# A change to a kernel

A Trainium2 kernel in Tile for eight cores. Each change is traced through the code before it is run; then its result is given, and at the end why.

## The inputs

From the reference program:

~~~python
D_MODEL = 1024
BATCH = 1
SEQ = 512
DEPTH = 2
GRID_W = 64
CTX_LEN = 256
CONV_W = 1024
CONV_K = 3
N_HEADS = 8
N_KV_HEADS = 2
HEAD_DIM = 128
GROUP = N_HEADS // N_KV_HEADS
Q_BLOCK = 128
ROPE_THETA = 10000.0
ROPE_AXIS_DIM = HEAD_DIM // 2
ROPE_PAIRS = ROPE_AXIS_DIM // 2
ATTN_SCALE = HEAD_DIM ** -0.5
GLA_HEADS = 4
GLA_DK = D_MODEL // 2
GLA_DV = D_MODEL
GLA_DKH = GLA_DK // GLA_HEADS
GLA_DVH = GLA_DV // GLA_HEADS
GLA_RANK = 16
GLA_TAU = 16.0
GLA_CHUNK = 64
N_BRANCH = 3
EPS = 1e-6
IN_SPLITS = (CONV_W, CONV_W, CONV_W, CONV_W,
             N_HEADS * HEAD_DIM, N_KV_HEADS * HEAD_DIM, N_KV_HEADS * HEAD_DIM,
             N_HEADS * HEAD_DIM,
             GLA_DK, GLA_DK, GLA_DV, GLA_RANK, GLA_RANK, GLA_DV,
             N_BRANCH * D_MODEL)
IN_WIDTH = sum(IN_SPLITS)
kernel_name = "hybrid_conv_gqa_gla_prefix_dit"
_drawn_inputs = setup_float32
def setup_float32(seed: int = 0) -> dict:
    key = jax.random.key(0)
    ks = jax.random.split(key, 24)
    n = jax.random.normal
    f32 = jnp.float32
    return {
        "x": n(ks[0], (BATCH, SEQ, D_MODEL), f32),
        "c": n(ks[1], (BATCH, D_MODEL), f32),
        "ctx": n(ks[2], (BATCH, CTX_LEN, D_MODEL), f32),
        "c_ctx": n(ks[3], (D_MODEL,), f32),
        "w_ada": n(ks[4], (DEPTH, D_MODEL, 3 * D_MODEL), f32) * D_MODEL ** -0.5,
        "b_ada": 0.02 * n(ks[5], (DEPTH, 3 * D_MODEL), f32),
        "g_pre": 1.0 + 0.02 * n(ks[6], (DEPTH, D_MODEL), f32),
        "g_post": 1.0 + 0.02 * n(ks[7], (DEPTH, D_MODEL), f32),
        "w_in": n(ks[8], (DEPTH, D_MODEL, IN_WIDTH), f32) * D_MODEL ** -0.5,
        "conv_w": n(ks[9], (DEPTH, CONV_K, CONV_W), f32) * CONV_K ** -0.5,
        "q_norm_g": 1.0 + 0.02 * n(ks[10], (DEPTH, HEAD_DIM), f32),
        "k_norm_g": 1.0 + 0.02 * n(ks[11], (DEPTH, HEAD_DIM), f32),
        "w_decay_fwd": n(ks[12], (DEPTH, GLA_RANK, GLA_DK), f32) * GLA_RANK ** -0.5,
        "b_decay_fwd": 0.01 * n(ks[13], (DEPTH, GLA_DK), f32),
        "w_decay_bwd": n(ks[14], (DEPTH, GLA_RANK, GLA_DK), f32) * GLA_RANK ** -0.5,
        "b_decay_bwd": 0.01 * n(ks[15], (DEPTH, GLA_DK), f32),
        "gla_norm_g": 1.0 + 0.02 * n(ks[16], (DEPTH, GLA_DVH), f32),
        "w_br_conv": n(ks[17], (DEPTH, CONV_W, D_MODEL), f32) * CONV_W ** -0.5,
        "w_br_attn": n(ks[18], (DEPTH, N_HEADS * HEAD_DIM, D_MODEL), f32) * (N_HEADS * HEAD_DIM) ** -0.5,
        "w_br_gla": n(ks[19], (DEPTH, GLA_DV, D_MODEL), f32) * GLA_DV ** -0.5,
        "b_gate": 0.02 * n(ks[20], (DEPTH, N_BRANCH * D_MODEL), f32),
        "w_out": n(ks[21], (DEPTH, D_MODEL, D_MODEL), f32) * D_MODEL ** -0.5,
    }
def setup_float32(seed=0):
    import zlib
    import numpy as np
    out = dict(_drawn_inputs(seed))
    spreads = {}
    factors = {'g_post': 3.634,
     'q_norm_g': 8.0,
     'k_norm_g': 8.0,
     'b_decay_fwd': 8.0,
     'b_decay_bwd': 8.0,
     'gla_norm_g': 8.0,
     'b_gate': 8.0}
    for name, (base, spread) in spreads.items():
        noise = np.random.default_rng([zlib.crc32(name.encode()), seed]).standard_normal(out[name].shape)
        drawn = base * np.exp(spread * noise) if base else spread * noise
        out[name] = __import__('jax').numpy.asarray(drawn.astype(out[name].dtype))
    for name, factor in factors.items():
        out[name] = (out[name] * factor).astype(out[name].dtype)
    return out
def setup_inputs():
    return {k: jnp.asarray(v).astype(jnp.bfloat16) for k, v in setup_float32(0).items()}
~~~

## The kernel

This version passes the check below. Parts that the changes do not touch are left out, as marked.

~~~python
import numpy as np
import ml_dtypes
from concourse import mybir
import concourse.bass as bass
from concourse.kernels.custom_comms.mesh import tile_mesh_allgather_device, tile_mesh_alltoall_device
BF = mybir.dt.bfloat16
F32 = mybir.dt.float32
ALU = mybir.AluOpType
ACT = mybir.ActivationFunctionType
RG = [list(range(8))]
EPS = 1e-6
W8 = ("core_a", "core_b", "hbm")
def input_shard_spec():
    return {"w_ada": (None, None, W8), "b_ada": (None, W8), "conv_w": (None, None, W8)}
def _tables():
# ... lines 16 to 28 left out
    same = (s // 64) == (tt // 64)
# ... lines 30 to 32 left out
    hh = (s // 32 == np.arange(4)[None, :]) * 1.0
    mf = same * (sl <= tl) * 1.0
    mb = same * (sl >= tl) * 1.0
    cb = np.concatenate([np.eye(128), lf, lb, mf, mb, hh, np.ones((128, 128))], 1).astype(ml_dtypes.bfloat16)
    return cs_q, own, cb
def kernel(tc, ins, outs):
    nc = tc.nc
    V, S, G, T = nc.vector, nc.scalar, nc.gpsimd, nc.tensor
# ... lines 41 to 44 left out
    import contextlib
    st = contextlib.ExitStack()
    with st:
        cp = st.enter_context(tc.sbuf_pool(name="cp", bufs=1))
# ... lines 49 to 55 stand in the diff
        tp = st.enter_context(tc.sbuf_pool(name="tp", bufs=2))
        pb = st.enter_context(tc.psum_pool(name="pb", bufs=2))
        p1 = st.enter_context(tc.psum_pool(name="p1", bufs=4))
        SYNC = mybir.DependencyInfo(mybir.DependencyClass.Sync, mybir.DependencyReason.DATA)
        chain = []
        def ld(out, in_, after=None, depth=3):
# ... lines 62 to 64 left out
            if after is not None:
                tc.add_manual_dep(i.ins, after.ins.name, SYNC, reason="load after exchange")
            chain.append(i)
            return i
        def big():
            return pb.tile([128, 1024], F32, name="big", tag="big")
        def one(dt=F32):
            return p1.tile([128, 512 if dt == F32 else 1024], dt, name="one", tag="one")
        pid = nc.sync.partition_id()
        rowsc = cp.tile([16, 128], BF, name="rowsc")
        rows = cp.tile([64, 128], BF, name="rows")
        G.memset(rows[:], 0.0)
        cb = cp.tile([128, 128 * 5 + 4 + 128], BF, name="cb")
        xo = cp.tile([96, 1024], BF, name="xo")
        S.dma_start(out=rowsc[0:8, :], in_=ins["c"][0].rearrange("(k p) -> k p", p=128))
        S.dma_start(out=rowsc[8:16, :], in_=ins["c_ctx"][:].rearrange("(k p) -> k p", p=128))
        nc.sync.dma_start(out=cb[:], in_=cb_d[:, :])
        wada = {}
        def load_ada(l, n, **kw):
            wada[l] = cp.tile([128, 8, 384], BF, name="wada", tag="wada")
            v = ins["w_ada"][l].rearrange("(k p) n -> p k n", p=128)
# ... lines 86 to 94 stand in the diff
        ident = cb[:, 0:128]
        Lm = [cb[:, 128:256], cb[:, 256:384]]
        mask = [cb[:, 384:512], cb[:, 512:640]]
        H4 = cb[:, 640:644]
        ones = cb[:, 644:772]
        of32 = cp.tile([128, 128], F32, name="of32")
        V.memset(of32[:], 1.0)
        if32 = cp.tile([96, 96], F32, name="if32")
        V.tensor_copy(if32[:], cb[0:96, 0:96])
        nh = cp.tile([128, 1], F32, name="nh")
        V.memset(nh[:], -0.5)
        def wcols(l, col, n, **kw):
            t = w8.tile([128, 8, 128], BF, name="w128", tag="w128") if n == 128 else wp.tile([128, 8, n], BF, name=f"w_n{n}", tag=f"w_n{n}")
            v = ins["w_in"][l].rearrange("(k p) n -> p k n", p=128)
            if n == 512:
                for q in range(2):
                    ld(t[:, 4 * q:4 * q + 4, :], v[:, 4 * q:4 * q + 4, bass.ds(col, n)], **kw)
# ... lines 112 to 131 stand in the diff
                W[nm] = []
                for hf in range(2):
                    t = w1.tile([128, 4, 1024], BF, name="wbr", tag="wbr")
# ... lines 135 to 141 stand in the diff
        csq = cp.tile([128, 2, 512], F32, name="csq")
        cso = cp.tile([96, 2, 128], F32, name="cso")
        G.memset(wd[:], 0.0)
        pr = one(BF)
        T.transpose(pr[:, 0:16], rowsc[:, :], ident[0:16, 0:16])
        cc_ = cp.tile([128, 16], F32, name="cc_")
        V.tensor_copy(cc_[:], pr[:, 0:16])
        th = cp.tile([128, 16], F32, name="th")
        S.activation(th[:], cc_[:], ACT.Tanh, scale=0.5)
        sc = cp.tile([128, 16], F32, name="sc")
        V.scalar_tensor_tensor(sc[:], th[:], 1.0, cc_[:], ALU.add, ALU.mult)
        c4 = cp.tile([128, 8, 4], BF, name="c4")
        sv = sc[:].rearrange("p (s k) -> p k s", s=2)
        V.tensor_scalar(c4[:, :, 0:2], sv, 0.5, None, ALU.mult)
        V.scalar_tensor_tensor(c4[:, :, 2:4], sv, 0.5, c4[:, :, 0:2], ALU.mult, ALU.subtract)
        pr2 = one(BF)
        T.transpose(pr2[:, 0:64], rows[:, :], ident[0:64, 0:64])
        cols = cp.tile([128, 64], F32, name="cols")
        V.tensor_copy(cols[:], pr2[:, 0:64])
        def mods(l):
            ps = one()
            for i in range(3):
                for k in range(8):
                    T.matmul(ps[:, i * 4:i * 4 + 4], lhsT=wada[l][:, k, i * 128:(i + 1) * 128], rhs=c4[:, k, :], start=(k == 0), stop=(k == 7))
            m = cp.tile([128, 3, 2], F32, name=f"mod_own{l}")
            lo = cp.tile([128, 3, 2], F32, name=f"mod_lo{l}")
            pv = ps[:, 0:12].rearrange("p (i s) -> p i s", i=3)
# ... lines 169 to 175 stand in the diff
            A = cp.tile([128, 8, 2], F32, name=f"A{l}")
            SH = cp.tile([128, 8, 2], F32, name=f"SH{l}")
            GT = cp.tile([128, 8, 2], F32, name=f"GT{l}")
            gp = cols[:, 8 * l:8 + 8 * l].unsqueeze(2).to_broadcast([128, 8, 2])
# ... lines 180 to 196 stand in the diff
        nc.sync.dma_start(out=wb[:, :, 128:256], in_=ins["b_decay_bwd"][:, bass.ds((pid // 2) * 128, 128)].rearrange("(o l) c -> o l c", o=1))
# ... lines 198 to 203 stand in the diff
        V.memset(rows2[:], 0.0)
# ... lines 205 to 220 stand in the diff
            return pv
        def col_rms(src, n, eps, name):
            sq = b7.tile([128, 8, 96], BF, name="b7", tag="b7")
            S.activation(sq[:, :, 0:n], src, ACT.Square)
# ... lines 225 to 245 stand in the diff
            av = a[0:npart, 0:nb * 64]
            bv = b[0:npart, 0:nb * 64].rearrange("p (n x i) -> p n x i", x=2, i=32)
            sv_ = src.rearrange("p (n x i) -> p n x i", x=2, i=32)
            V.tensor_tensor(av, src, cosv, op=ALU.mult)
            for x_ in range(2):
                V.tensor_tensor(bv[:, :, x_, :], sv_[:, :, 1 - x_, :], sinv.rearrange("p (n x i) -> p n x i", x=2, i=32)[:, :, x_, :], op=ALU.mult)
            V.tensor_tensor(out, av, b[0:npart, 0:nb * 64], op=ALU.add)
        cols2 = cp.tile([128, 16], F32, name="cols2")
        pay = ap.tile([128, 8, 224], BF, name="pay", tag="pay")
        G.memset(pay[96:128, :, 96:224], 0.0)
        vm = ap.tile([128, 6, 2, 128], BF, name="vm", tag="vm")
        G.memset(vm[0:64, :, 1, :], 0.0)
# ... lines 258 to 313 stand in the diff
            segs = ((0, 64, 0),) if last else ((0, 64, 0), (64, 32, 512))
            def a2a(src, name, f):
                dst = ap.tile([128, 8, f], BF, name=name, tag=name[:2])
                tile_mesh_alltoall_device(tc, dst[:], src[:], replica_groups=RG, stream=name)
                return dst
            def silu2(w):
                ps = proj(w, not last)
                t = lg.tile([128, 768], BF, name="lg", tag="lg")
                S.activation(t[:, 0:NTOK], ps[:, 0:NTOK], ACT.Tanh, scale=0.5)
                V.scalar_tensor_tensor(t[:, 0:NTOK], t[:, 0:NTOK], 1.0, ps[:, 0:NTOK], ALU.add, ALU.mult)
                return t
# ... lines 325 to 336 stand in the diff
            def hblocks(i):
                if i < 4:
                    return [(j * 64, 64, 2 * i + j, 0) for j in range(2)]
                return [(j * 32, 32, 4 * (i - 4) + j, 64) for j in range(4)]
            qn = tr.tile([128, 768], F32, name="tr", tag="tr")
            vg = ap.tile([128, 6, 128], BF, name="vg", tag="vg")
            ssq = ap.tile([128, 6], F32, name="ssq", tag="ssq")
            for pr_ in range(3):
                ps = one()
                for j in range(2):
                    i = 2 * pr_ + j
                    wq = W["qv"] if i < ntile_q else W["qv"][:, :, 128:256]
# ... lines 349 to 355 stand in the diff
                    for j in range(2):
# ... lines 357 to 366 stand in the diff
            zs = []
            for (t0, nt_) in ((0, 2), (2, 2), (4, 2)):
                ps = one()
                for j in range(nt_):
                    i = t0 + j
                    blk = hblocks(i)
                    o = ps[:, j * 256:(j + 1) * 256]
                    T.matmul(o, lhsT=ones[0:1, :], rhs=wb[0:1, l, :], start=True, stop=False, skip_group_check=True)
                    for n, (p0, m, r_, tt0) in enumerate(blk):
                        T.matmul(ps[p0:p0 + m, j * 256:(j + 1) * 256], lhsT=rA[:, r_, tt0:tt0 + m], rhs=wd[:, l, :], start=False, stop=True, skip_group_check=True, tile_position=(0, p0))
                e = tr.tile([128, 512], F32, name="tr", tag="tr")
                w_ = nt_ * 256
                S.activation(e[:, 0:w_], ps[:, 0:w_], ACT.Abs)
                S.activation(e[:, 0:w_], e[:, 0:w_], ACT.Exp, scale=-1.0)
                zs.append((ps, e, t0, nt_, w_))
# ... lines 382 to 387 stand in the diff
                for i in range(6):
                    c0 = (8 + 4 * i if i < 4 else 4 * (i - 4)) if d == 0 else 4 * i
                    T.matmul(hv_[:, d, c0:c0 + 4], lhsT=la[:, i, d * 128:(d + 1) * 128], rhs=H4, start=True, stop=True)
            hs = tp.tile([128, 2, 24], F32, name="hs", tag="hs")
            V.tensor_copy(hs[:], hv_)
            gd = ap.tile([128, 2, 11], F32, name="gd", tag="gd")
            V.tensor_tensor(gd[:], hs[:, :, 1:23:2], hs[:, :, 2:24:2], op=ALU.add)
            S.activation(gd[:], gd[:], ACT.Exp, scale=1.0 / 16)
            q2, k2 = [], []
            CL = float(np.exp(40.0))
            for d in range(2):
                ps = big()
                for i in range(6):
                    T.matmul(ps[:, i * 128:(i + 1) * 128], lhsT=la[:, i, d * 128:(d + 1) * 128], rhs=Lm[d], start=True, stop=True)
                ex = tr.tile([128, 768], F32, name="tr", tag="tr")
                S.activation(ex[:], ps[:, 0:768], ACT.Exp, scale=-1.0 / 16)
                kk = ap.tile([128, 768], BF, name=f"k2_{d}", tag=f"k2_{d}")
                V.scalar_tensor_tensor(kk[:], ex[:], CL, gk[:], ALU.min, ALU.mult)
                ex2 = tr.tile([128, 768], F32, name="tr", tag="tr")
                S.activation(ex2[:, 0:NTOK], ps[:, 0:NTOK], ACT.Exp, scale=1.0 / 16)
                qq = ap.tile([128, 768], BF, name=f"q2_{d}", tag=f"q2_{d}")
# ... lines 409 to 414 stand in the diff
                V.tensor_copy(qr[:, 512:768], qn[:, 512:768])
            pqt = one(BF)
            for i in range(ntile_q):
                T.transpose(pqt[:, i * 128:(i + 1) * 128], qr[:, i * 128:(i + 1) * 128], ident)
            qT = ap.tile([128, 768], BF, name="qT", tag="qT")
            S.copy(qT[:, 0:NTOK], pqt[:, 0:NTOK])
# ... lines 421 to 423 left out
            for d in range(2):
                pkt = one(BF)
                for i in range(6):
                    T.transpose(pkt[:, i * 128:(i + 1) * 128], k2[d][:, i * 128:(i + 1) * 128], ident)
                kt = b7.tile([128, 768], BF, name="b7", tag="b7")
                S.copy(kt[:], pkt[:, 0:768])
# ... lines 430 to 432 left out
            for grp in range(3):
                for d in range(2):
                    tiles = [4, 5, 0, 1, 2, 3] if d == 0 else [5, 4, 3, 2, 1, 0]
                    ps = one()
# ... lines 437 to 440 left out
                    for a in range(2):
                        i = tiles[2 * grp + a]
                        for cc in ((0, 1) if d == 0 else (1, 0)):
                            c = 2 * i + cc
                            gi = step[d] - 1 if d == 0 else 11 - step[d]
                            Tn = tp.tile([128, 128], F32, name=f"T{d}", tag=f"T{d}")
                            if step[d] == 0:
                                V.tensor_copy(Tn[:], pu[:, a, cc, :])
                            else:
                                gcol = gd[:, d, gi:gi + 1]
                                if not (last and i >= 4):
                                    S.activation(Rb[:, d, c, :], Tprev[d][:], ACT.Copy, scale=gcol)
                                if step[d] < 11:
                                    V.scalar_tensor_tensor(Tn[:], Tprev[d][:], gcol, pu[:, a, cc, :], ALU.mult, ALU.add)
                            Tprev[d] = Tn
                            step[d] += 1
            for d in range(2):
                for grp in range(1 if last else 2):
                    n = 4 if grp == 0 else 2
                    ps = one()
                    for a in range(n):
                        i = grp * 4 + a
                        T.matmul(ps[:, a * 128:(a + 1) * 128], lhsT=k2[d][:, i * 128:(i + 1) * 128], rhs=q2[d][:, i * 128:(i + 1) * 128], start=True, stop=True)
# ... lines 464 to 470 stand in the diff
                for d in range(2):
                    for cc in range(2):
                        c = 2 * i + cc
                        if (d == 0 and c == 8) or (d == 1 and c == 11):
                            continue
                        s2 = slice(c * 64, (c + 1) * 64)
                        mm.append((Rb[:, d, c, :], q2[d][:, s2], po[:, s2]))
                for n, (a, b, o) in enumerate(mm):
                    T.matmul(o, lhsT=a, rhs=b, start=(n == 0), stop=(n == len(mm) - 1), skip_group_check=True)
            sqo = b7.tile([128, 768], BF, name="b7", tag="b7")
            S.activation(sqo[:, 0:NTOK], po[:, 0:NTOK], ACT.Square)
            NC = NT + 2
            srcC = ap.tile([128, 8, NC], BF, name=f"srcC{l}", tag="srcC")
            G.memset(srcC[:, :, NT:NC], 0.0)
            gam = cols2[:, 12 + l:13 + l]
            for (a, n, off) in segs:
                V.scalar_tensor_tensor(srcC[:, :, a:a + n], po[:, off:off + 8 * n].rearrange("p (r t) -> p r t", t=n), gam, v8(szg, slice(off, off + 8 * n), n), ALU.mult, ALU.mult)
            pss = one()
            for r_ in range(8):
                T.matmul(pss[0:64, r_:r_ + 1], lhsT=sqo[:, r_ * 64:(r_ + 1) * 64], rhs=ones[:, 0:1], start=True, stop=True)
            if not last:
                for r_ in range(8):
                    T.matmul(pss[64:96, r_:r_ + 1], lhsT=sqo[:, 512 + r_ * 32:512 + (r_ + 1) * 32], rhs=ones[:, 0:1], start=True, stop=True)
            V.tensor_copy(srcC[0:NT, :, NT], pss[0:NT, 0:8])
            dC = a2a(srcC, f"dC{l}", NC)
# ... lines 496 to 498 left out
            for (tiles, (a, n, off)) in zip(([0, 1, 2, 3], [4, 5]), segs):
                pa = one()
                for i in tiles:
# ... lines 502 to 505 left out
                    if not pc:
# ... lines 507 to 510 left out
                        ax = mybir.AxisListType.XY
                    else:
# ... lines 513 to 515 left out
                        ax = mybir.AxisListType.X
                    mx = tp.tile([128, 1], F32, name="mx", tag="mx")
                    V.tensor_reduce(mx[:], pin, axis=ax, op=ALU.max)
                    V.tensor_scalar(mx[:], mx[:], -sB, None, ALU.mult)
                    sm = tp.tile([128, 1], F32, name="sm", tag="sm")
                    S.activation(pout, pin, ACT.Exp, bias=mx[:], scale=sB, accum_out=sm[:])
                    rs = tp.tile([128, 1], F32, name="rs", tag="rs")
# ... lines 523 to 525 left out
                    V.tensor_scalar(pf, pf, rs[:], None, ALU.mult)
                    pp = one(BF)
                    ppv = pp[:].rearrange("p (r q) -> p r q", r=8)
                    pT = b7.tile([128, 8, 128], BF, name="pT", tag="pT", bufs=2)
                    w = 32 if pc else 96
                    for r in range(8):
                        b0 = 64 if pc else 0
                        T.transpose(ppv[b0:b0 + w, r, :], pf[:, r * w:(r + 1) * w], ident, tile_position=(0, b0))
                    (S.copy if i % 2 == 0 else V.tensor_copy)(pT[b0:b0 + w], ppv[b0:b0 + w])
                    for r in range(8):
# ... lines 536 to 625 stand in the diff
~~~

## The check

Each version is built for the chip and then run in the instruction-level simulator with its race detector on. The run must end, and the outputs must be finite and agree with the reference within bounds. A version can fail by a data race, a semaphore race, a deadlock, NaN or inf, wrong values, a read of memory that it has not written, or a refusal by the build. The simulator fills memory that was never written with NaN and refuses most reads of bytes that still belong to an earlier tile. Tile gives a tile its slot at its first write; tiles of one tag take their slots in the order in which the code first writes them, while other ready work may be reordered; a deadlock over slots is found when the kernel is built. The race detector takes semaphore waits and drains, with what follows from them, as order. Queue order serves between TensorE's matmuls and transposes, except in the row-tile case below; on another engine it does not order a compute instruction's write after an earlier compute instruction's read, whatever the distance. It also counts as data races, when nothing orders them, two engines on one PSUM bank and 32-partition quadrant, reads included; two matmuls from different row tiles of one tiling mode into one bank and quadrant; and two Pool instructions in which different Q7 cores both read or both write the same 16 partitions, the cores being counted from each operand's start partition. A wait on an engine's compute instruction covers its earlier compute instructions. Most reads of SBUF or PSUM bytes last written under another tensor's name are refused, padding included.

## Change 1, to the kernel above

~~~diff
--- before.py
+++ after.py
@@ -49,7 +49,7 @@
         wp = st.enter_context(tc.sbuf_pool(name="wp", bufs=1))
         w1 = st.enter_context(tc.sbuf_pool(name="w1", bufs=5))
         w8 = st.enter_context(tc.sbuf_pool(name="w8", bufs=7))
-        lg = st.enter_context(tc.sbuf_pool(name="lg", bufs=7))
+        lg = st.enter_context(tc.sbuf_pool(name="lg", bufs=6))
         tr = st.enter_context(tc.sbuf_pool(name="tr", bufs=5))
         b7 = st.enter_context(tc.sbuf_pool(name="b7", bufs=4))
         ap = st.enter_context(tc.sbuf_pool(name="ap", bufs=1))
@@ -86,9 +86,9 @@
             for q in range(n):
                 k = slice(q * 8 // n, (q + 1) * 8 // n)
                 ld(wada[l][:, k, :], v[:, k, :], **kw)
-        load_ada(0, 2)
         nc.sync.dma_start(out=xo[0:64, :], in_=ins["x"][0, bass.ds(pid * 64, 64), :])
         nc.sync.dma_start(out=xo[64:96, :], in_=ins["ctx"][0, bass.ds(pid * 32, 32), :])
+        load_ada(0, 2)
         S.dma_start(out=rows[32:38, :], in_=ins["b_ada"][:, :].rearrange("l (i p) -> (l i) p", p=128))
         S.dma_start(out=rows[0:16, :], in_=ins["g_pre"][:, :].rearrange("l (k p) -> (l k) p", p=128))
         S.dma_start(out=rows[16:32, :], in_=ins["g_post"][:, :].rearrange("l (k p) -> (l k) p", p=128))
@@ -112,20 +112,19 @@
             else:
                 ld(t[:], v[:, :, bass.ds(col, n)], **kw)
             return t
-        def load_own(l):
-            return {"r": wcols(l, 8704, 32), "kv": wcols(l, 5120, 512)}
+        def load_own(l, **kw):
+            return {"r": wcols(l, 8704, 32), "kv": wcols(l, 5120, 512, **kw)}
         def load_gla(l, W, **kw):
+            W["gk"] = wcols(l, (pid // 2) * 128 + 7168, 128)
+            W["gq"] = wcols(l, (pid // 2) * 128 + 6656, 128, **kw)
             t = wp.tile([128, 8, 256], BF, name="w_qv", tag="w_qv")
             wi = ins["w_in"][l].rearrange("(k p) n -> p k n", p=128)
             ld(t[:, :, 128:256], wi[:, :, bass.ds(pid * 128 + 7680, 128)], **kw)
             ld(t[:, :, 0:128], wi[:, :, bass.ds(pid * 128 + 4096, 128)], **kw)
             W["qv"] = t
-            W["gk"] = wcols(l, (pid // 2) * 128 + 7168, 128, **kw)
-            W["gq"] = wcols(l, (pid // 2) * 128 + 6656, 128, **kw)
         def load_rest(l, W, **kw):
-            for nm, c in (("zg", 8736), ("za", 5632), ("ac", 1024), ("ax", 2048), ("az", 3072), ("ab", 0)):
+            for nm, c in (("ac", 1024), ("ax", 2048), ("az", 3072), ("ab", 0), ("mg0", 9760), ("mg1", 10784), ("zg", 8736), ("mg2", 11808), ("za", 5632)):
                 W[nm] = wcols(l, pid * 128 + c, 128, **kw)
-            W["mg"] = [wcols(l, pid * 128 + 9760 + 1024 * i, 128, **kw) for i in range(3)]
         def load_post(l, W, names):
             for nm in names:
                 v = ins[nm][l].rearrange("(k p) n -> p k n", p=128)
@@ -135,7 +134,6 @@
                     for q in range(2):
                         ld(t[:, 2 * q:2 * q + 2, :], v[:, 4 * hf + 2 * q:4 * hf + 2 * q + 2, :])
                     W[nm].append(t)
-        W0 = load_own(0)
         wd = cp.tile([32, 2, 256], BF, name="wd")
         wb = cp.tile([1, 2, 256], BF, name="wb")
         gqk = cp.tile([128, 2, 2, 128], BF, name="gqk")
@@ -169,7 +167,7 @@
             V.tensor_copy(lo[:], pv[:, :, 2:4])
             V.tensor_tensor(m[:], pv[:, :, 0:2], lo[:], op=ALU.add)
             bcol = cols[:, 32 + 3 * l:35 + 3 * l]
-            V.tensor_tensor(m[:], m[:], bcol.unsqueeze(2).to_broadcast([128, 3, 2]), op=ALU.add)
+            em = V.tensor_tensor(m[:], m[:], bcol.unsqueeze(2).to_broadcast([128, 3, 2]), op=ALU.add)
             ma = cp.tile([128, 8, 6], F32, name=f"mod_all{l}")
             tile_mesh_allgather_device(tc, ma[:], m[:].rearrange("p i s -> p (i s)"), "R p f -> S p R f", replica_groups=RG, stream=f"mod{l}")
             mv = ma[:].rearrange("p r (i s) -> p (r i) s", s=2)
@@ -180,17 +178,20 @@
             go = cols[:, 16 + 8 * l:24 + 8 * l].unsqueeze(2).to_broadcast([128, 8, 2])
             V.tensor_tensor(A[:], mv[:, 8:16, :], gp, op=ALU.mult)
             V.tensor_tensor(A[:], A[:], gp, op=ALU.add)
-            ev = V.tensor_copy(SH[:], mv[:, 0:8, :])
+            V.tensor_copy(SH[:], mv[:, 0:8, :])
             V.tensor_tensor(GT[:], mv[:, 16:24, :], go, op=ALU.mult)
-            return A, SH, GT, ev
+            return A, SH, GT, em
         md0 = mods(0)
+        W0 = load_own(0, after=md0[3])
         px = one(BF)
         pxv = px[:].rearrange("p (k t) -> p k t", k=8)
         for k in range(8):
             T.transpose(pxv[:, k, 0:96], xo[:, k * 128:(k + 1) * 128], ident[0:96, 0:96])
-        x = ap.tile([128, 8, 96], F32, name="x_0", tag="x_0")
-        V.tensor_copy(x[:], pxv[:, :, 0:96])
-        load_gla(0, W0, after=md0[3])
+        SEG = {"l": (0, 64), "c": (64, 96)}
+        x = {}
+        for sg, (a, b) in SEG.items():
+            x[sg] = ap.tile([128, 8, b - a], F32, name="x_" + sg, tag="x_" + sg)
+            V.tensor_copy(x[sg][:], pxv[:, :, a:b])
         nc.sync.dma_start(out=wd[0:16, :, 0:128], in_=ins["w_decay_fwd"][:, :, bass.ds((pid // 2) * 128, 128)].rearrange("l r c -> r l c"))
         nc.sync.dma_start(out=wd[16:32, :, 128:256], in_=ins["w_decay_bwd"][:, :, bass.ds((pid // 2) * 128, 128)].rearrange("l r c -> r l c"))
         nc.sync.dma_start(out=wb[:, :, 0:128], in_=ins["b_decay_fwd"][:, bass.ds((pid // 2) * 128, 128)].rearrange("(o l) c -> o l c", o=1))
@@ -198,6 +199,8 @@
         for l in range(2):
             S.dma_start(out=gqk[:, l, 0, :], in_=ins["q_norm_g"][l:l + 1, :].broadcast_to([128, 128]))
             S.dma_start(out=gqk[:, l, 1, :], in_=ins["k_norm_g"][l:l + 1, :].broadcast_to([128, 128]))
+        gqf = cp.tile([128, 2, 2, 128], F32, name="gqf")
+        V.tensor_scalar(gqf[:], gqk[:], float(128 ** 0.5), None, ALU.mult)
         nc.sync.dma_start(out=cso[:], in_=own_d[bass.ds(pid, 1), :, :].rearrange("o t (s c) -> (o t) s c", s=2))
         nc.sync.dma_start(out=csq[:], in_=csq_d[:, :].rearrange("p (s c) -> p s c", s=2))
         rows2 = cp.tile([16, 128], BF, name="rows2")
@@ -205,16 +208,16 @@
         nc.sync.dma_start(out=rows2[0:6, :], in_=ins["b_gate"][:, :].rearrange("l (i q) -> (l i) q", q=1024)[:, bass.ds(pid * 128, 128)])
         nc.sync.dma_start(out=rows2[6:12, :], in_=ins["conv_w"][:, :, :].rearrange("l i p -> (l i) p"))
         nc.sync.dma_start(out=rows2[12:14, :], in_=ins["gla_norm_g"][:, bass.ds((pid % 2) * 128, 128)])
-        def rsqrt(ps_ap, shape, scale, eps, name):
+        def rsqrt(ps_ap, shape, eps, name):
+            r = tp.tile(shape, F32, name=name, tag=name + "_r")
             v = tp.tile(shape, F32, name=name, tag=name + "_v")
-            V.tensor_scalar(v[:], ps_ap, scale, eps, ALU.mult, ALU.add)
-            r = tp.tile(shape, F32, name=name, tag=name + "_r")
+            V.tensor_scalar(v[:], ps_ap, eps, None, ALU.add)
             G.tensor_tensor(r[:], v[:], nh[0:shape[0], 0:1].to_broadcast(shape), op=ALU.pow)
             return r
-        def bcast_rows(r, n, nh_):
+        def bcast_rows(r, n, nh_, f):
             dg = tp.tile([96, 4, 96], F32, name="dg", tag="dg", bufs=1)
             for j in range(nh_):
-                V.tensor_scalar(dg[0:n, j, 0:n], if32[0:n, 0:n], r[0:n, j:j + 1], None, ALU.mult)
+                V.tensor_scalar(dg[0:n, j, 0:n], if32[0:n, 0:n], r[0:n, j:j + 1], f, ALU.mult, ALU.mult)
             ps = one()
             pv = ps[:, 0:nh_ * n].rearrange("p (h t) -> p h t", h=nh_)
             T.matmul(pv, lhsT=of32[0:n, :], rhs=dg[0:n, 0:nh_, 0:n], start=True, stop=True)
@@ -225,21 +228,20 @@
             ps = one()
             for k in range(8):
                 T.matmul(ps[0:n, 0:1], lhsT=sq[:, k, 0:n], rhs=ones[:, 0:1], start=(k == 0), stop=(k == 7))
-            r = rsqrt(ps[0:n, 0:1], [n, 1], 1.0 / 1024, eps, name)
-            return bcast_rows(r, n, 1)
-        def bc8(r, n):
-            return r.to_broadcast([128, 8, n])
-        def make_h(x, md):
-            A, SH = md[0], md[1]
-            xa = tr.tile([128, 8, 96], F32, name="tr", tag="tr")
-            r = col_rms(x[:], 96, EPS, "rx")
-            for s, (a, b) in enumerate(((0, 64), (64, 96))):
-                V.tensor_tensor(xa[:, :, a:b], x[:, :, a:b], A[:, :, s:s + 1].to_broadcast([128, 8, b - a]), op=ALU.mult)
-            V.tensor_tensor(xa[:], xa[:], bc8(r, 96), op=ALU.mult)
-            h = ap.tile([128, 8, 96], BF, name="h_own", tag="h_own")
-            for s, (a, b) in enumerate(((0, 64), (64, 96))):
-                V.tensor_tensor(h[:, :, a:b], xa[:, :, a:b], SH[:, :, s:s + 1].to_broadcast([128, 8, b - a]), op=ALU.add)
-            return h
+            r = rsqrt(ps[0:n, 0:1], [n, 1], 1024 * eps, name)
+            return bcast_rows(r, n, 1, 32.0)
+        def make_h(sg, md, l):
+            n = SEG[sg][1] - SEG[sg][0]
+            s = "lc".index(sg)
+            xa = tr.tile([128, 8, n], F32, name="tr", tag="tr")
+            r = col_rms(x[sg][:], n, EPS, "rx" + sg)
+            V.tensor_tensor(xa[:], x[sg][:], md[0][:, :, s:s + 1].to_broadcast([128, 8, n]), op=ALU.mult)
+            V.tensor_tensor(xa[:], xa[:], r.to_broadcast([128, 8, n]), op=ALU.mult)
+            h = ap.tile([128, 8, n], BF, name="h_own" + sg, tag="h_own" + sg)
+            ev = V.tensor_tensor(h[:], xa[:], md[1][:, :, s:s + 1].to_broadcast([128, 8, n]), op=ALU.add)
+            hA = ap.tile([128, 8, 8, n], BF, name="h_all" + sg, tag="h_all" + sg)
+            tile_mesh_allgather_device(tc, hA[:].rearrange("p r k t -> p r (k t)"), h[:].rearrange("p k t -> p (k t)"), "R p f -> S p R f", replica_groups=RG, stream="h" + sg)
+            return h, hA, ev
         def rope(src, cosv, sinv, npart, nb, out, tag):
             a = tr.tile([128, 768], F32, name="tr", tag="tr")
             b = tr.tile([128, 768], F32, name="tr", tag="tr")
@@ -258,56 +260,53 @@
         G.memset(vm[64:128, :, 0, :], 0.0)
         u = ap.tile([128, 772], BF, name="u", tag="u")
         G.memset(u[:], 0.0)
+        H = {sg: make_h(sg, md0, 0) for sg in "lc"}
+        load_gla(0, W0, after=H["l"][2])
+        W1 = None
         for l in range(2):
             last = l == 1
             W = W0 if l == 0 else W1
             md = md0 if l == 0 else md1
             NT = 64 if last else 96
             NTOK = 512 if last else 768
-            h = make_h(x, md)
-            hA = ap.tile([128, 8, 8, 96], BF, name="h_all", tag="h_all")
-            tile_mesh_allgather_device(tc, hA[:].rearrange("p r k t -> p r (k t)"), h[:].rearrange("p k t -> p (k t)"), "R p f -> S p R f", replica_groups=RG, stream="h")
+            hl, hAl, _ = H["l"]
+            hc, hAc, _ = H["c"]
             prr = one()
-            for k in range(8):
-                T.matmul(prr[0:32, 0:96], lhsT=W["r"][:, k, :], rhs=h[:, k, :], start=(k == 0), stop=(k == 7))
+            for (hs_, a, b) in ((hl, 0, 64), (hc, 64, 96)):
+                for k in range(8):
+                    T.matmul(prr[0:32, a:b], lhsT=W["r"][:, k, :], rhs=hs_[:, k, :], start=(k == 0), stop=(k == 7))
             ro = ap.tile([32, 96], BF, name="r_own", tag="r_own")
             S.copy(ro[:], prr[0:32, 0:96])
             rA = ap.tile([32, 8, 96], BF, name="r_all", tag="r_all")
             tile_mesh_allgather_device(tc, rA[:], ro[:], "R p f -> S p R f", replica_groups=RG, stream="r")
             pkv = one()
-            for k in range(8):
-                T.matmul(pkv[0:96, :], lhsT=h[:, k, :], rhs=W["kv"][:, k, :], start=(k == 0), stop=(k == 7))
+            for (hs_, a, b) in ((hl, 0, 64), (hc, 64, 96)):
+                for k in range(8):
+                    T.matmul(pkv[a:b, :], lhsT=hs_[:, k, :], rhs=W["kv"][:, k, :], start=(k == 0), stop=(k == 7), skip_group_check=True, tile_position=(0, a))
             for hh in range(2):
                 S.copy(pay[0:96, 4 * hh:4 * hh + 4, 96:224], pkv[0:96, 256 + 128 * hh:384 + 128 * hh].unsqueeze(1).to_broadcast([96, 4, 128]))
             junk = tp.tile([128, 128], F32, name="junk", tag="junk")
             ssk = tp.tile([96, 2], F32, name="ssk", tag="ssk")
             for hh in range(2):
                 S.activation(junk[0:96, :], pkv[0:96, hh * 128:(hh + 1) * 128], ACT.Square, accum_out=ssk[:, hh:hh + 1])
-            rk = rsqrt(ssk[:], [96, 2], 1.0 / 128, EPS, "rk")
+            rk = rsqrt(ssk[:], [96, 2], 128 * EPS, "rk")
             kn = tp.tile([96, 2, 128], F32, name="kn", tag="kn")
             for hh in range(2):
-                V.scalar_tensor_tensor(kn[:, hh, :], pkv[0:96, hh * 128:(hh + 1) * 128], rk[:, hh:hh + 1], gqk[0:96, l, 1, :], ALU.mult, ALU.mult)
+                V.scalar_tensor_tensor(kn[:, hh, :], pkv[0:96, hh * 128:(hh + 1) * 128], rk[:, hh:hh + 1], gqf[0:96, l, 1, :], ALU.mult, ALU.mult)
             kr = tp.tile([96, 2, 128], BF, name="kr", tag="kr")
             for hh in range(2):
                 rope(kn[:, hh, :], cso[:, 0, :], cso[:, 1, :], 96, 2, kr[:, hh, :], "rok")
-            pkt = one(BF)
-            for hh in range(2):
-                T.transpose(pkt[:, hh * 96:(hh + 1) * 96], kr[:, hh, :], ident[0:96, 0:96])
-            for hh in range(2):
-                V.tensor_copy(pay[:, 4 * hh:4 * hh + 4, 0:96], pkt[:, hh * 96:(hh + 1) * 96].unsqueeze(1).to_broadcast([128, 4, 96]))
-            kvA = ap.tile([128, 8, 224], BF, name="kv_all", tag="kv_all")
-            tile_mesh_alltoall_device(tc, kvA[:], pay[:], replica_groups=RG, stream="kv")
             if l == 0:
                 pr3 = one(BF)
                 T.transpose(pr3[:, 0:16], rows2[:, :], ident[0:16, 0:16])
                 V.tensor_copy(cols2[:], pr3[:, 0:16])
             def proj(w, ctx):
-                ps = big()
+                ps = big() if ctx else one()
                 for k in range(8):
-                    i0 = T.matmul(ps[:, 0:512], lhsT=w[:, k, :], rhs=hA[:, :, k, 0:64], start=(k == 0), stop=(k == 7))
+                    T.matmul(ps[:, 0:512], lhsT=w[:, k, :], rhs=hAl[:, :, k, :], start=(k == 0), stop=(k == 7))
                 if ctx:
                     for k in range(8):
-                        T.matmul(ps[:, 512:768], lhsT=w[:, k, :], rhs=hA[:, :, k, 64:96], start=(k == 0), stop=(k == 7))
+                        T.matmul(ps[:, 512:768], lhsT=w[:, k, :], rhs=hAc[:, :, k, :], start=(k == 0), stop=(k == 7))
                 return ps
             def v8(t, sl, n):
                 return t[:, sl].rearrange("p (r t) -> p r t", t=n)
@@ -325,12 +324,13 @@
             ntile_q = 4 if last else 6
             ps = proj(W["gk"], True)
             gk = lg.tile([128, 768], BF, name="lg", tag="lg")
-            ev = S.copy(gk[:], ps[:, 0:768])
+            S.copy(gk[:], ps[:, 0:768])
             if l == 0:
-                load_rest(0, W0, after=None)
-                load_post(0, W0, ("w_br_conv", "w_br_attn", "w_br_gla"))
+                load_rest(0, W0)
                 load_ada(1, 2)
+                load_post(0, W0, ("w_br_conv", "w_br_gla"))
                 W1 = load_own(1)
+                load_post(0, W0, ("w_br_attn",))
             ps = proj(W["gq"], not last)
             gq = lg.tile([128, 768], BF, name="lg", tag="lg")
             S.activation(gq[:, 0:NTOK], ps[:, 0:NTOK], ACT.Copy, scale=float(128 ** -0.5))
@@ -349,7 +349,7 @@
                     o0 = j * 256 if i < ntile_q else j * 256 + 128
                     for k in range(8):
                         for (p0, m, r_, t0) in hblocks(i):
-                            T.matmul(ps[p0:p0 + m, o0:j * 256 + 256], lhsT=hA[:, r_, k, t0:t0 + m], rhs=wq[:, k, :], start=(k == 0), stop=(k == 7), skip_group_check=True, tile_position=(0, p0))
+                            T.matmul(ps[p0:p0 + m, o0:j * 256 + 256], lhsT=(hAc if t0 else hAl)[:, r_, k, :], rhs=wq[:, k, :], start=(k == 0), stop=(k == 7), skip_group_check=True, tile_position=(0, p0))
                 pv = ps[:].rearrange("p (j c) -> p j c", j=2)
                 S.copy(vg[:, 2 * pr_:2 * pr_ + 2, :], pv[:, :, 128:256])
                 if 2 * pr_ < ntile_q:
@@ -357,10 +357,10 @@
                         i = 2 * pr_ + j
                         jk = tp.tile([128, 128], F32, name="junk", tag="junk")
                         S.activation(jk[:], pv[:, j, 0:128], ACT.Square, accum_out=ssq[:, i:i + 1])
-                    r2 = rsqrt(ssq[:, 2 * pr_:2 * pr_ + 2], [128, 2], 1.0 / 128, EPS, "rq")
+                    r2 = rsqrt(ssq[:, 2 * pr_:2 * pr_ + 2], [128, 2], 128 * EPS, "rq")
                     for j in range(2):
                         i = 2 * pr_ + j
-                        V.scalar_tensor_tensor(qn[:, i * 128:(i + 1) * 128], pv[:, j, 0:128], r2[:, j:j + 1], gqk[:, l, 0, :], ALU.mult, ALU.mult)
+                        V.scalar_tensor_tensor(qn[:, i * 128:(i + 1) * 128], pv[:, j, 0:128], r2[:, j:j + 1], gqf[:, l, 0, :], ALU.mult, ALU.mult)
             V.tensor_copy(vm[0:64, :, 0, :], vg[0:64, :, :])
             V.tensor_copy(vm[64:128, :, 1, :], vg[64:128, :, :])
             la = ap.tile([128, 6, 256], BF, name="la", tag="la")
@@ -382,6 +382,36 @@
             for (ps, e, t0, nt_, w_) in zs:
                 S.activation(e[:, 0:w_], e[:, 0:w_], ACT.Ln, bias=1.0)
                 V.scalar_tensor_tensor(la[:, t0:t0 + nt_, :].rearrange("p a b -> p (a b)"), ps[:, 0:w_], 0.0, e[:, 0:w_], ALU.min, ALU.subtract)
+            ps = proj(W["ac"], not last)
+            ac = lg.tile([128, 768], BF, name="lg", tag="lg")
+            S.copy(ac[:, 0:NTOK], ps[:, 0:NTOK])
+            ps = proj(W["ax"], not last)
+            if last:
+                G.memset(u[:, 513:514], 0.0)
+            V.tensor_tensor(u[:, 1:513], ps[:, 0:512], ac[:, 0:512], op=ALU.mult)
+            if not last:
+                V.tensor_tensor(u[:, 515:771], ps[:, 512:768], ac[:, 512:768], op=ALU.mult)
+            ncv = 512 if last else 770
+            wc = [cols2[:, 6 + 3 * l + i:7 + 3 * l + i] for i in range(3)]
+            cv = lg.tile([128, 770], F32, name="cv", tag="cv", bufs=1)
+            S.activation(cv[:, 0:ncv], u[:, 1:1 + ncv], ACT.Copy, scale=wc[1])
+            V.scalar_tensor_tensor(cv[:, 0:ncv], u[:, 0:ncv], wc[0], cv[:, 0:ncv], ALU.mult, ALU.add)
+            V.scalar_tensor_tensor(cv[:, 0:ncv], u[:, 2:2 + ncv], wc[2], cv[:, 0:ncv], ALU.mult, ALU.add)
+            saz = silu2(W["az"])
+            ps = proj(W["ab"], not last)
+            V.tensor_tensor(saz[:, 0:NTOK], saz[:, 0:NTOK], ps[:, 0:NTOK], op=ALU.mult)
+            srcA = ap.tile([128, 8, NT], BF, name=f"srcA{l}", tag="srcA")
+            for (a, n, off) in segs:
+                o2 = 0 if off == 0 else 514
+                G.tensor_tensor(srcA[:, :, a:a + n], v8(saz, slice(off, off + 8 * n), n), v8(cv, slice(o2, o2 + 8 * n), n), op=ALU.mult)
+            dA = a2a(srcA, f"dA{l}", NT)
+            srcG = ap.tile([128, 8, 3, NT], BF, name=f"srcG{l}", tag="srcG")
+            gb = cp.tile([128, 3], F32, name=f"gb{l}")
+            V.tensor_scalar(gb[:], cols2[:, 3 * l:3 + 3 * l], 0.5, None, ALU.mult)
+            def gate(i):
+                ps = proj(W[f"mg{i}"], not last)
+                for (a, n, off) in segs:
+                    S.activation(srcG[:, :, i, a:a + n], ps[:, off:off + 8 * n].rearrange("p (r t) -> p r t", t=n), ACT.Tanh, bias=gb[:, i:i + 1], scale=0.5)
             phs = one()
             hv_ = phs[:, 0:48].rearrange("p (d c) -> p d c", d=2)
             for d in range(2):
@@ -409,6 +439,15 @@
                 V.scalar_tensor_tensor(qq[:, 0:NTOK], ex2[:, 0:NTOK], CL, gq[:, 0:NTOK], ALU.min, ALU.mult)
                 q2.append(qq)
                 k2.append(kk)
+            gate(0)
+            gate(1)
+            pkt = one(BF)
+            for hh in range(2):
+                T.transpose(pkt[:, hh * 96:(hh + 1) * 96], kr[:, hh, :], ident[0:96, 0:96])
+            for hh in range(2):
+                V.tensor_copy(pay[:, 4 * hh:4 * hh + 4, 0:96], pkt[:, hh * 96:(hh + 1) * 96].unsqueeze(1).to_broadcast([128, 4, 96]))
+            kvA = ap.tile([128, 8, 224], BF, name="kv_all", tag="kv_all")
+            tile_mesh_alltoall_device(tc, kvA[:], pay[:], replica_groups=RG, stream="kv")
             qr = b7.tile([128, 768], BF, name="b7", tag="b7")
             rope(qn[:, 0:512], csq[:, 0, :], csq[:, 1, :], 128, 8, qr[:, 0:512], "roq")
             if not last:
@@ -464,7 +503,10 @@
                     V.tensor_tensor(att[:, d, grp * 512:grp * 512 + n * 128].rearrange("p (a t) -> p a t", a=n), ps[:, 0:n * 128].rearrange("p (a t) -> p a t", a=n),
                                     mask[d].unsqueeze(1).to_broadcast([128, n, 128]), op=ALU.mult)
             szg = silu2(W["zg"])
-            po = big()
+            gate(2)
+            dG = ap.tile([128, 8, 3 * NT], BF, name=f"dG{l}", tag="dG")
+            tile_mesh_alltoall_device(tc, dG[:], srcG[:].rearrange("p r s t -> p r (s t)"), replica_groups=RG, stream="dG")
+            po = one() if last else big()
             for i in range(ntile_q):
                 sl = slice(i * 128, (i + 1) * 128)
                 mm = [(vg[:, i, :], att[:, 0, sl], po[:, sl]), (vg[:, i, :], att[:, 1, sl], po[:, sl])]
@@ -536,90 +578,63 @@
                         T.matmul(pa[:, i * 128 - off:i * 128 - off + 128], lhsT=kvA[b0:b0 + w, r, 96:224], rhs=pT[b0:b0 + w, r, :], start=(r == 0), stop=(r == 7))
                 V.tensor_tensor(srcB[:, :, a:a + n], pa[:, 0:8 * n].rearrange("p (r t) -> p r t", t=n), v8(sza, slice(off, off + 8 * n), n), op=ALU.mult)
             dB = a2a(srcB, f"dB{l}", NT)
-            ps = proj(W["ac"], not last)
-            ac = lg.tile([128, 768], BF, name="lg", tag="lg")
-            S.copy(ac[:, 0:NTOK], ps[:, 0:NTOK])
-            ps = proj(W["ax"], not last)
-            if last:
-                G.memset(u[:, 513:514], 0.0)
-            V.tensor_tensor(u[:, 1:513], ps[:, 0:512], ac[:, 0:512], op=ALU.mult)
-            if not last:
-                V.tensor_tensor(u[:, 515:771], ps[:, 512:768], ac[:, 512:768], op=ALU.mult)
-            ncv = 512 if last else 770
-            wc = [cols2[:, 6 + 3 * l + i:7 + 3 * l + i] for i in range(3)]
-            cv = lg.tile([128, 770], F32, name="cv", tag="cv", bufs=1)
-            S.activation(cv[:, 0:ncv], u[:, 1:1 + ncv], ACT.Copy, scale=wc[1])
-            V.scalar_tensor_tensor(cv[:, 0:ncv], u[:, 0:ncv], wc[0], cv[:, 0:ncv], ALU.mult, ALU.add)
-            V.scalar_tensor_tensor(cv[:, 0:ncv], u[:, 2:2 + ncv], wc[2], cv[:, 0:ncv], ALU.mult, ALU.add)
-            saz = silu2(W["az"])
-            ps = proj(W["ab"], not last)
-            V.tensor_tensor(saz[:, 0:NTOK], saz[:, 0:NTOK], ps[:, 0:NTOK], op=ALU.mult)
-            srcA = ap.tile([128, 8, NT], BF, name=f"srcA{l}", tag="srcA")
-            for (a, n, off) in segs:
-                o2 = 0 if off == 0 else 514
-                G.tensor_tensor(srcA[:, :, a:a + n], v8(saz, slice(off, off + 8 * n), n), v8(cv, slice(o2, o2 + 8 * n), n), op=ALU.mult)
-            dA = a2a(srcA, f"dA{l}", NT)
-            srcG = ap.tile([128, 8, 3, NT], BF, name=f"srcG{l}", tag="srcG")
-            gb = cp.tile([128, 3], F32, name=f"gb{l}")
-            V.tensor_scalar(gb[:], cols2[:, 3 * l:3 + 3 * l], 0.5, None, ALU.mult)
-            for i in range(3):
-                ps = proj(W["mg"][i], not last)
-                for (a, n, off) in segs:
-                    S.activation(srcG[:, :, i, a:a + n], ps[:, off:off + 8 * n].rearrange("p (r t) -> p r t", t=n), ACT.Tanh, bias=gb[:, i:i + 1], scale=0.5)
-            dG = ap.tile([128, 8, 3 * NT], BF, name=f"dG{l}", tag="dG")
-            tile_mesh_alltoall_device(tc, dG[:], srcG[:].rearrange("p r s t -> p r (s t)"), replica_groups=RG, stream="dG")
             if l == 0:
                 md1 = mods(1)
                 load_gla(1, W1)
                 load_post(0, W0, ("w_out",))
                 load_rest(1, W1)
             dGv = dG[:].rearrange("p r (s t) -> p r s t", s=3)
-            y = tr.tile([128, 8, 96], F32, name="tr", tag="tr")
-            yb = ap.tile([128, 8, NT], BF, name=f"yb{l}", tag="yb")
-            for b, nm in enumerate(("w_br_conv", "w_br_attn", "w_br_gla")):
-                a = (dA, dB, None)[b]
-                if b == 2:
-                    vs = tp.tile([96, 4], F32, name="vs", tag="vs")
-                    V.tensor_tensor(vs[0:NT, :], dC[0:NT, 0:8:2, NT], dC[0:NT, 1:8:2, NT], op=ALU.add)
-                    rg = rsqrt(vs[0:NT, :], [NT, 4], 1.0 / 256, EPS, f"rg")
-                    rgb = bcast_rows(rg, NT, 4)
-                    a = ap.tile([128, 8, NT], BF, name=f"aC{l}", tag="aC")
-                    for j in range(2):
-                        V.tensor_tensor(a[:, j:8:2, :], dC[:, j:8:2, 0:NT], rgb, op=ALU.mult)
-                ps = big()
+            vs = tp.tile([96, 4], F32, name="vs", tag="vs")
+            V.tensor_tensor(vs[0:NT, :], dC[0:NT, 0:8:2, NT], dC[0:NT, 1:8:2, NT], op=ALU.add)
+            rg = rsqrt(vs[0:NT, :], [NT, 4], 256 * EPS, "rg")
+            rgb = bcast_rows(rg, NT, 4, 16.0)
+            aC = ap.tile([128, 8, NT], BF, name=f"aC{l}", tag="aC")
+            for j in range(2):
+                V.tensor_tensor(aC[:, j:8:2, :], dC[:, j:8:2, 0:NT], rgb, op=ALU.mult)
+            def branch(b, nm, a, a0, n):
+                ps = big() if n > 64 else one()
                 pv = ps[:].rearrange("p (j t) -> p j t", j=8)
                 for j in range(8):
                     for k in range(8):
-                        T.matmul(pv[:, j, 0:NT], lhsT=W[nm][k // 4][:, k % 4, j * 128:(j + 1) * 128], rhs=a[:, k, 0:NT], start=(k == 0), stop=(k == 7))
-                if b == 0:
-                    V.scalar_tensor_tensor(y[:, :, 0:NT], dGv[:, :, b, :], 1.0, pv[:, :, 0:NT], ALU.add, ALU.mult)
-                else:
-                    yt = tr.tile([128, 8, 96], F32, name="tr", tag="tr")
-                    V.scalar_tensor_tensor(yt[:, :, 0:NT], dGv[:, :, b, :], 1.0, pv[:, :, 0:NT], ALU.add, ALU.mult)
-                    V.tensor_tensor(y[:, :, 0:NT] if b == 1 else yb[:], y[:, :, 0:NT], yt[:, :, 0:NT], op=ALU.add)
-            ps = big()
-            pv = ps[:].rearrange("p (j t) -> p j t", j=8)
-            for j in range(8):
-                for k in range(8):
-                    T.matmul(pv[:, j, 0:NT], lhsT=W["w_out"][k // 4][:, k % 4, j * 128:(j + 1) * 128], rhs=yb[:, k, :], start=(k == 0), stop=(k == 7))
-            GT = md[2]
-            m = tr.tile([128, 8, 96], F32, name="tr", tag="tr")
-            r = col_rms(pv[:, :, 0:NT], NT, 16 * EPS, "ro")
-            for s, (a, b) in enumerate(((0, 64), (64, 96))[:1 if last else 2]):
-                V.tensor_tensor(m[:, :, a:b], pv[:, :, a:b], GT[:, :, s:s + 1].to_broadcast([128, 8, b - a]), op=ALU.mult)
-            V.tensor_tensor(m[:, :, 0:NT], m[:, :, 0:NT], bc8(r, NT), op=ALU.mult)
+                        T.matmul(pv[:, j, 0:n], lhsT=W[nm][k // 4][:, k % 4, j * 128:(j + 1) * 128], rhs=a[:, k, a0:a0 + n], start=(k == 0), stop=(k == 7))
+                yt = tr.tile([128, 8, 96], F32, name="tr", tag="tr")
+                V.scalar_tensor_tensor(yt[:, :, 0:n], dGv[:, :, b, a0:a0 + n], 1.0, pv[:, :, 0:n], ALU.add, ALU.mult)
+                return yt
+            yA = branch(0, "w_br_conv", dA, 0, NT)
+            yC = branch(2, "w_br_gla", aC, 0, NT)
+            y = ap.tile([128, 8, 96], F32, name="y", tag="y")
+            G.tensor_tensor(y[:, :, 0:NT], yA[:, :, 0:NT], yC[:, :, 0:NT], op=ALU.add)
+            H = {}
+            for sg in ("l",) if last else ("l", "c"):
+                a0, a1 = SEG[sg]
+                n = a1 - a0
+                s = "lc".index(sg)
+                yB = branch(1, "w_br_attn", dB, a0, n)
+                yb = ap.tile([128, 8, 64], BF, name="yb", tag="yb")
+                V.tensor_tensor(yb[:, :, 0:n], y[:, :, a0:a1], yB[:, :, 0:n], op=ALU.add)
+                ps = one()
+                pv = ps[:].rearrange("p (j t) -> p j t", j=8)
+                for j in range(8):
+                    for k in range(8):
+                        T.matmul(pv[:, j, 0:n], lhsT=W["w_out"][k // 4][:, k % 4, j * 128:(j + 1) * 128], rhs=yb[:, k, 0:n], start=(k == 0), stop=(k == 7))
+                r = col_rms(pv[:, :, 0:n], n, 16 * EPS, "ro" + sg)
+                m = tr.tile([128, 8, 64], F32, name="tr", tag="tr")
+                V.tensor_tensor(m[:, :, 0:n], pv[:, :, 0:n], md[2][:, :, s:s + 1].to_broadcast([128, 8, n]), op=ALU.mult)
+                V.tensor_tensor(m[:, :, 0:n], m[:, :, 0:n], r.to_broadcast([128, 8, n]), op=ALU.mult)
+                if not last:
+                    V.tensor_tensor(x[sg][:], x[sg][:], m[:, :, 0:n], op=ALU.add)
+                    H[sg] = make_h(sg, md1, 1)
             if not last:
-                V.tensor_tensor(x[:], x[:], m[:], op=ALU.add)
-                load_post(1, W1, ("w_br_conv", "w_br_attn", "w_br_gla", "w_out"))
+                load_post(1, W1, ("w_br_conv", "w_br_gla", "w_br_attn", "w_out"))
             else:
                 xb = b7.tile([128, 8, 64], BF, name="b7", tag="b7")
-                V.tensor_tensor(xb[:], x[:, :, 0:64], m[:, :, 0:64], op=ALU.add)
+                V.tensor_tensor(xb[:], x["l"][:], m[:], op=ALU.add)
                 pf = one(BF)
                 for k in range(8):
                     T.transpose(pf[64 * (k // 4):64 * (k // 4) + 64, (k % 4) * 128:(k % 4 + 1) * 128], xb[:, k, :], ident)
                 of = ap.tile([128, 512], BF, name="of", tag="of")
                 V.tensor_copy(of[:], pf[:, 0:512])
-                oa = ap.tile([128, 8, 512], BF, name="oa", tag="h_all")
+                oa = ap.tile([128, 8, 512], BF, name="oa", tag="h_alll")
                 tile_mesh_allgather_device(tc, oa[:], of[:], "R p f -> S p R f", replica_groups=RG, stream="out")
                 for hf in range(2):
                     (nc.sync, nc.scalar)[hf].dma_start(out=outs[0][0].rearrange("(r t) d -> t r d", t=64)[:, :, hf * 512:(hf + 1) * 512], in_=oa[hf * 64:(hf + 1) * 64])
~~~

### Trace

1. Hunks in order.
 - Pool `lg` goes from 7 to 6 bufs; the `xo` loads move ahead of `load_ada(0, 2)`.
 - `load_rest` changes the order of tag `w128` (7 slots) and renames `mg` to `mg0..mg2`.
 - `W0 = load_own(0, after=md0[3])` now follows `mods(0)`, which returns `em`.
 - `x` becomes two tiles, `l` (64 columns) and `c` (32).
 - `gqf` is new; `rsqrt` drops its scale and `bcast_rows` takes a factor.
 - `make_h` works per segment with its own gather and tags `h_ownl/c`, `h_alll/c`.
 - `prr`, `pkv` and `proj` run per segment; `proj` takes one bank without context.
 - The conv branch and the gates move earlier; the `kv` all-to-all, `wada` and `wbr` loads are reordered.
 - The output phase becomes `branch` plus a loop over segments.

2. `lg`: can six slots starve? First writes per layer are gk, gq, ac, saz, szg, and sza (its line is left out, its use in `srcB` printed). `cv` has its own tag. The seventh is layer 1's gk, which needs one of layer 0's six tiles released; the printed last reader of layer 0's gk is the `kk` operation. Six suffice.

3. `w128` order, layer 0: 1 gk, 2 gq, 3 ac, 4 ax, 5 az, 6 ab, 7 mg0, 8 mg1, 9 zg, 10 mg2, 11 za. Tile 8 needs gk released, 9 gq, 10 ac, 11 ax. The uses run gk, gq, ac, ax, az, ab, gate(0), gate(1), zg, gate(2), so each release precedes its need. Layer 1's gk is 12 and needs az; 18 (mg0) needs za; 19 (mg1) needs gk of layer 1, used first there. The remaining tiles of `load_rest(1)` and then `load_post(1)` are not needed before that use. No cycle.

4. `wbr`, five slots: conv0, conv1, gla0, gla1, attn0; attn1 needs conv0. `load_ada(1, 2)` and `load_own(1)` come before attn1 in the load chain, so `mods(1)` does not depend on the blocked load. `branch(0, ...)` uses conv and frees conv0, after which attn1 can load. w_out0 takes conv1 and w_out1 takes gla0, freed by `branch(2, ...)`. Both segments then read attn and w_out, and layer 1's conv0 takes gla1, conv1 takes attn0. In layer 1 attn1 is the 14th and needs tile 9, its own conv0, used in `yA`. The order of use matches the load order. Lines 62 to 64 of `ld` are left out.

5. `after` arguments: `em` is a DVE operation inside `mods(0)`, which needs only `wada[0]`, `c4` and `cols`. None needs `W0`. `H["l"][2]` is the `h` write, which needs no `load_gla` result. `W1 = None` is replaced before `load_gla(1, W1)`.

6. Norm arithmetic: `(sum + 1024*eps)**-0.5 * 32` equals the former mean form, with 16*EPS for the output norm likewise. For 128, `gqf` carries sqrt(128), and 128 * EPS agrees; for 256, factor 16. `gqf` reads all four quarters of `gqk`, written by the two DMAs for each of two layers. The extra immediate in `bcast_rows` sits beside a pointer scalar in one tensor_scalar, an fp32 pair.

7. `prr`: group `a:b` = 0:64 runs eight matmuls and stops before 64:96 starts. Does the second start damage the first? The Trainium skill's PSUM page says a first matmul clears bits over the bank and quadrants, not data; the first group adds nothing more, so its sums stay.

8. `pkv`: rows 0:64 with tile position (0, 0), rows 64:96 with (0, 64). Output start partitions match the column tiles, K is 128 in both, and the quadrants 0-1 and 2 differ. Row 96 and up is not read: `pkv[0:96, ...]`. Legal.

9. `proj`: context runs write 0:512 in bank 0 and 512:768 in bank 1 of `big`. In layer 1 `gk` still passes True, so it gets `big`; all others read only 0:NTOK = 512, the width of `one`. `hAc[:, :, k, :]` is 8×32 = 256 columns. In the q loop `hblocks` gives m = 64 with t0 = 0 and m = 32 with t0 = 64, matching the widths of `hAl` and `hAc`.

10. PSUM slots of `one` (four). Does anything hold all four? The three `zs` tiles are drained by the `la` operations before `proj(W["ac"])` in layer 1. In the segment loop the w_out bank stays while `col_rms` takes a sum bank and, once that is read, a broadcast bank: two live at a time. `po = one()` in layer 1 is followed by `pss`; two. Columns of `po` end at 512, since c reaches 7.

11. `branch`: n = 96 uses `big`, j stride 128, so j = 3 ends at 480 and j = 4 starts at 512; no straddle. n = 64 or 32 uses `one`, stride 64. `dGv[:, :, b, a0:a0 + n]` indexes conv 0, attn 1, gla 2 as gated. `rhs=a[:, k, a0:a0 + n]` for c takes 64:96 of `dB`, where `segs` puts the context.

12. `yb` is written 0:n and read 0:n; one slot, so the c pass waits on the l matmuls. `m` in layer 1 is wholly written (n = 64) before `m[:]` is read. `y` reads `yA` and `yC` on GpSimd, both SBUF. `tr` holds yA, yC, then yB, m, xa; at most a few of five.

13. Moved kv exchange: `kr` is written before and held in `tp` until the transposes; `pay[:, ..., 0:96]` gets both hh halves, `pay[0:96, ..., 96:224]` the v copy, rows 96:128 the memset. All of `pay` is written before the all-to-all. `kvA` readers stand after it.

14. Moved conv block: `u` is zeroed up front, `cols2` written under `l == 0` earlier, `segs`, `a2a` and `silu2` defined above. `gate` fills all three slices of `srcG` before `dG`; `dGv` follows.

15. Layer 1's `h_alll` is rewritten once layer 0's projections have finished; all stand earlier in the code. `oa` is 8×512 bf16 = 8192 bytes, equal to 8×8×64×2, and wholly gathered before it is read.

16. Space: plus 3072 for `y` and 2048 for `gqf`, minus 1536 for `lg` and 512 for `yb`; x and h_all are only split. Growth is about 3 KiB plus small `tp` tags; the total cannot be formed from the printed lines.

17. No fault follows from the printed code. The riskiest new accesses are the split `pkv` groups, closed by `tile_position=(0, a)` on disjoint quadrants, and the sixth `wbr` tile, closed by `branch(0, ...)` freeing conv0 before attention is read. The forecast is that the version passes; unseen space and the gather streams remain the risk.

Verdict before the run: it passes the check (chance of passing: 82 in 100).

### Result

The version passed the check.

## Why change 1 passed

A near version deadlocked:

~~~text
concourse.bass_interp.DeadlockException: Deadlock detected!
Tile dA1_2490 (needed by I-2493, InstRemoteDMABroadcastHostgenTriggerAnt from custom_comms/mesh.py::135) is waiting for a slot of tag 'dA' of pool 'ap' (bufs=1); all of that tag's slots are held by dA0_779.
Tile wbr_464 (needed by I-465, InstDMACopy from kernel.py::62) is waiting for a slot of tag 'wbr' (without tag= or offset=, a tile's tag is its name) of pool 'w1' (bufs=5); all of that tag's slots are held by wbr_444, wbr_447, wbr_450, wbr_453, wbr_461.
[cut]
~~~

From that version to this one (the hunks that bear on the fault; one other is left out):

~~~diff
--- before.py
+++ after.py
@@ -585,4 +585,24 @@
                 load_rest(1, W1)
             dGv = dG[:].rearrange("p r (s t) -> p r s t", s=3)
+            vs = tp.tile([96, 4], F32, name="vs", tag="vs")
+            V.tensor_tensor(vs[0:NT, :], dC[0:NT, 0:8:2, NT], dC[0:NT, 1:8:2, NT], op=ALU.add)
+            rg = rsqrt(vs[0:NT, :], [NT, 4], 256 * EPS, "rg")
+            rgb = bcast_rows(rg, NT, 4, 16.0)
+            aC = ap.tile([128, 8, NT], BF, name=f"aC{l}", tag="aC")
+            for j in range(2):
+                V.tensor_tensor(aC[:, j:8:2, :], dC[:, j:8:2, 0:NT], rgb, op=ALU.mult)
+            def branch(b, nm, a, a0, n):
+                ps = big() if n > 64 else one()
+                pv = ps[:].rearrange("p (j t) -> p j t", j=8)
+                for j in range(8):
+                    for k in range(8):
+                        T.matmul(pv[:, j, 0:n], lhsT=W[nm][k // 4][:, k % 4, j * 128:(j + 1) * 128], rhs=a[:, k, a0:a0 + n], start=(k == 0), stop=(k == 7))
+                yt = tr.tile([128, 8, 96], F32, name="tr", tag="tr")
+                V.scalar_tensor_tensor(yt[:, :, 0:n], dGv[:, :, b, a0:a0 + n], 1.0, pv[:, :, 0:n], ALU.add, ALU.mult)
+                return yt
+            yA = branch(0, "w_br_conv", dA, 0, NT)
+            yC = branch(2, "w_br_gla", aC, 0, NT)
+            y = ap.tile([128, 8, 96], F32, name="y", tag="y")
+            G.tensor_tensor(y[:, :, 0:NT], yA[:, :, 0:NT], yC[:, :, 0:NT], op=ALU.add)
             H = {}
             for sg in ("l",) if last else ("l", "c"):
@@ -590,29 +610,7 @@
                 n = a1 - a0
                 s = "lc".index(sg)
-                y = tr.tile([128, 8, 64], F32, name="tr", tag="tr")
+                yB = branch(1, "w_br_attn", dB, a0, n)
                 yb = ap.tile([128, 8, 64], BF, name="yb", tag="yb")
-                for b, nm in ((0, "w_br_conv"), (2, "w_br_gla"), (1, "w_br_attn")):
-                    a = (dA, dB, None)[b]
-                    o = a0
-                    if b == 2:
-                        vs = tp.tile([96, 4], F32, name="vs", tag="vs")
-                        V.tensor_tensor(vs[0:n, :], dC[a0:a1, 0:8:2, NT], dC[a0:a1, 1:8:2, NT], op=ALU.add)
-                        rg = rsqrt(vs[0:n, :], [n, 4], 256 * EPS, "rg" + sg)
-                        rgb = bcast_rows(rg, n, 4, 16.0)
-                        a = ap.tile([128, 8, 64], BF, name="aC", tag="aC")
-                        o = 0
-                        for j in range(2):
-                            V.tensor_tensor(a[:, j:8:2, 0:n], dC[:, j:8:2, a0:a1], rgb, op=ALU.mult)
-                    ps = one()
-                    pv = ps[:].rearrange("p (j t) -> p j t", j=8)
-                    for j in range(8):
-                        for k in range(8):
-                            T.matmul(pv[:, j, 0:n], lhsT=W[nm][k // 4][:, k % 4, j * 128:(j + 1) * 128], rhs=a[:, k, o:o + n], start=(k == 0), stop=(k == 7))
-                    if b == 0:
-                        V.scalar_tensor_tensor(y[:, :, 0:n], dGv[:, :, b, a0:a1], 1.0, pv[:, :, 0:n], ALU.add, ALU.mult)
-                    else:
-                        yt = tr.tile([128, 8, 64], F32, name="tr", tag="tr")
-                        V.scalar_tensor_tensor(yt[:, :, 0:n], dGv[:, :, b, a0:a1], 1.0, pv[:, :, 0:n], ALU.add, ALU.mult)
-                        V.tensor_tensor(y[:, :, 0:n] if b == 2 else yb[:, :, 0:n], y[:, :, 0:n], yt[:, :, 0:n], op=ALU.add)
+                V.tensor_tensor(yb[:, :, 0:n], y[:, :, a0:a1], yB[:, :, 0:n], op=ALU.add)
                 ps = one()
                 pv = ps[:].rearrange("p (j t) -> p j t", j=8)
~~~

The tightest place is tag `wbr`: five slots, six branch tiles. `load_post(0, W0, ("w_br_conv", "w_br_gla"))` and one attention tile fill all five; the second attention tile needs the first conv tile's slot.

Here `yA = branch(0, "w_br_conv", dA, 0, NT)` and `yC = branch(2, ...)` cover both segments before the loop, so conv is finished before `yB = branch(1, "w_br_attn", dB, a0, n)` reads attention.

The near version ran conv, gla, attn inside `for sg`. Conv and `dA` then stayed in use until segment `c`. Segment `l`'s attention matmuls needed the second attention tile, waiting for conv's slot. Segment `c`'s conv could not overtake: its `one()` tile is first written after segment `l`'s w_out `one()` in code order, and that one needs `yb`, hence the finished attention product. Its `y` tile of tag `tr` likewise comes after segment `l`'s attention `yt`. That closes the cycle.

The message fits: `wbr_464` waits while `wbr_444`, `wbr_447`, `wbr_450`, `wbr_453`, `wbr_461` hold all five slots (attn's second half against conv, gla and attn's first half: each tile's number is followed by its two loads, and the gap from 453 to 461 is gla's last two loads plus the two tiles and three loads of `load_own(1)`), and `dA1_2490` waits for `dA0_779`, whose segment `c` read never came. The rest is cut.

The deciding rule is the stated slot rule, with the message: tiles of one tag are first written in code order, and a slot frees only after the last access, read or write, of the tile that holds it. The `lg` cut is not the cure.

On a chip. No chip run of this version is shown, and a pass in the simulator leaves that open.

The trace in hindsight. The forecast was right. Step 4 decided it: "`branch(0, ...)` uses conv and frees conv0, after which attn1 can load". Step 17 named the same line among the riskiest. The recounts hold: layer 1's second attention tile is the 14th `wbr` tile and needs the 9th; space growth is 3072 + 2048 - 1536 - 512 = 3072 bytes apart from small tags. Step 2 leaned on the left-out `sza` line, and step 4 noted the left-out body of `ld`. The pass settles the slot orders and that the tiles fit, which step 16 could not total.

To carry over. When a loop is split into segments that reuse weight tiles, list each tile's last reader over all segments. With fewer slots than tiles, the tile whose slot is reused must be finished in every segment before the late tile is first read.
